# A change to a kernel

A Trainium2 kernel in raw Bass for eight cores. Each change is traced through the code before it is run; then its result is given, and at the end why.

## The inputs

From the reference program:

~~~python
D_MODEL = 1024
BATCH = 16
SEQ = 2048
DEPTH = 2
MEM_TOKENS = 256
HEAD_DIM = 64
MIX_WIDTH = D_MODEL
MLA_WIDTH = MIX_WIDTH // 2
MEM_WIDTH = MIX_WIDTH // 4
CONV_CH = MIX_WIDTH - MLA_WIDTH - MEM_WIDTH
N_MLA_HEADS = MLA_WIDTH // HEAD_DIM
N_MEM_HEADS = MEM_WIDTH // HEAD_DIM
QK_NOPE_DIM = 64
QK_ROPE_DIM = 32
QK_HEAD_DIM = QK_NOPE_DIM + QK_ROPE_DIM
V_HEAD_DIM = HEAD_DIM
Q_LORA_RANK = D_MODEL // 4
KV_LORA_RANK = D_MODEL // 8
CONV_K = 3
IN_SPLITS = (Q_LORA_RANK, KV_LORA_RANK, QK_ROPE_DIM, MEM_WIDTH, CONV_CH, CONV_CH, CONV_CH)
IN_PROJ_WIDTH = sum(IN_SPLITS)
D_FF = 2816
N_EXPERTS = 8
TOP_K = 2
EXPERT_FF = D_FF // TOP_K
N_DENSE = (DEPTH + 1) // 2
N_MOE = DEPTH // 2
Q_BLOCK = 128
ROPE_THETA = 10000.0
EPS = 1e-6
kernel_name = 'hybrid_mla_mem_shortconv_moe'
def setup_inputs(seed: int = 0) -> dict:
    key = jax.random.key(seed)
    ks = jax.random.split(key, 24)
    f32 = jnp.float32
    def nrm(k, shape, fan_in):
        return jax.random.normal(k, shape, f32) * (fan_in ** -0.5)
    def gain(k, shape):
        return 1.0 + 0.02 * jax.random.normal(k, shape, f32)
    L = DEPTH
    return {
        'x': jax.random.normal(ks[0], (BATCH, SEQ, D_MODEL), f32),
        'mem': jax.random.normal(ks[1], (BATCH, MEM_TOKENS, D_MODEL), f32),
        'g_mix': gain(ks[2], (L, D_MODEL)),
        'w_in': nrm(ks[3], (L, D_MODEL, IN_PROJ_WIDTH), D_MODEL),
        'g_q_lat': gain(ks[4], (L, Q_LORA_RANK)),
        'w_q_up': nrm(ks[5], (L, Q_LORA_RANK, N_MLA_HEADS * QK_HEAD_DIM), Q_LORA_RANK),
        'g_kv_lat': gain(ks[6], (L, KV_LORA_RANK)),
        'w_kv_up': nrm(ks[7], (L, KV_LORA_RANK, N_MLA_HEADS * (QK_NOPE_DIM + V_HEAD_DIM)), KV_LORA_RANK),
        'g_q_mla': gain(ks[8], (L, QK_HEAD_DIM)),
        'g_k_mla': gain(ks[9], (L, QK_HEAD_DIM)),
        'g_mem': gain(ks[10], (L, D_MODEL)),
        'w_mem_kv': nrm(ks[11], (L, D_MODEL, 2 * MEM_WIDTH), D_MODEL),
        'g_q_mem': gain(ks[12], (L, HEAD_DIM)),
        'g_k_mem': gain(ks[13], (L, HEAD_DIM)),
        'conv_w': nrm(ks[14], (L, CONV_K, CONV_CH), CONV_K),
        'g_out': gain(ks[15], (L, MIX_WIDTH)),
        'w_out': nrm(ks[16], (L, MIX_WIDTH, D_MODEL), MIX_WIDTH),
        'g_ffn': gain(ks[17], (L, D_MODEL)),
        'w_dense_gu': nrm(ks[18], (N_DENSE, D_MODEL, 2 * D_FF), D_MODEL),
        'w_dense_down': nrm(ks[19], (N_DENSE, D_FF, D_MODEL), D_FF),
        'w_router': nrm(ks[20], (N_MOE, D_MODEL, N_EXPERTS), D_MODEL),
        'w_expert_gu': nrm(ks[21], (N_MOE, N_EXPERTS, D_MODEL, 2 * EXPERT_FF), D_MODEL),
        'w_expert_down': nrm(ks[22], (N_MOE, N_EXPERTS, EXPERT_FF, D_MODEL), EXPERT_FF),
    }
~~~

## The kernel

This version passes the check below. Parts that the changes do not touch are left out, as marked.

~~~python
import math
import numpy as np
import concourse.bass as bass
import concourse.mybir as mybir
from concourse.bass_utils import run_bass_kernel_spmd
F32 = mybir.dt.float32
BF16 = mybir.dt.bfloat16
I32 = mybir.dt.int32
U32 = mybir.dt.uint32
U8 = mybir.dt.uint8
ALU = mybir.AluOpType
AF = mybir.ActivationFunctionType
AX = mybir.AxisListType
NCORES = 8
SEQ_PER_CORE = 2
S = 2048
D = 1024
KC = 8
TB = 512
NTB = S // TB
MEMT = 256
EPS = 1e-6
NH = 8
NMH = 4
EFF = 1408
NJ = EFF // 128
# ... lines 27 to 33 left out
NSL = 4
NOTK = 1
NPC = 88
NXR = 4
NTOK = SEQ_PER_CORE * S
NE = 8
EB = 256
NBLK = 2 * NTOK // EB + NE - 1
REG = NTOK // EB + 1
HROW = 1056
DUMPB = NE * REG
HSROWS = DUMPB * EB
GRPS = ((0, 3), (3, 6), (6, 9), (9, 11))
DGRPS = ((0, 6), (6, 11))
NCOLT = 1 + len(GRPS) + len(DGRPS)
SKIP = 1 << 27
class Op:
    __slots__ = ("q", "sem", "fn", "deps", "qidx", "semidx", "waits", "signal", "sigval", "clock", "inc")
class Prog:
    QUEUES = ("pe", "act", "dve", "pool", "sp")
    NDMA = 12
    def __init__(self):
        self.ops = []
        self.qops = {q: [] for q in self.QUEUES}
# ... lines 58 to 62 left out
    def add(self, q, fn, reads=(), writes=(), dma=False):
        op = Op()
        op.q = q
        op.fn = fn
        op.signal = False
        op.waits = []
        deps = set()
# ... lines 70 to 73 left out
        for k in reads:
            w = self.lastw.get(k)
            if w is not None:
                deps.add(w)
        for k in writes:
            w = self.lastw.get(k)
            if w is not None:
                deps.add(w)
            for r in self.readers.get(k, ()):
                deps.add(r)
        for k in reads:
            self.readers.setdefault(k, []).append(op)
# ... lines 86 to 88 left out
        if dma:
            rr = self.dma_rr.get(q, 0)
            op.sem = "dma_%s_%d" % (q, rr % self.NDMA)
            self.dma_rr[q] = rr + 1
            op.inc = 16
            op.signal = True
            prev = self.last_on_sem.get(op.sem)
            if prev is not None:
                deps.add(prev)
        else:
            op.sem = q
            op.inc = 1
        self.last_on_sem[op.sem] = op
        deps.discard(op)
        op.deps = deps
        op.qidx = len(self.qops[q])
        op.semidx = self.semcount.get(op.sem, 0)
        self.semcount[op.sem] = op.semidx + 1
        self.qops[q].append(op)
        self.ops.append(op)
        return op
    def fence(self, exclude=()):
        for _ in range(2):
            lasts = [o for o in self.last_on_sem.values() if o not in exclude]
            for q in self.QUEUES:
                op = self.add(q, None, (), ())
                for l in lasts:
                    if l is not op:
                        op.deps.add(l)
    def finalize(self):
        clocks = {q: {} for q in self.QUEUES}
        for op in self.ops:
            clk = clocks[op.q]
            need = {}
            for d in op.deps:
                if d.sem == op.q:
# ... lines 125 to 128 left out
                if clk.get(d.sem, -1) >= d.semidx:
                    continue
                cur = need.get(d.sem)
                if cur is None or cur.semidx < d.semidx:
                    need[d.sem] = d
            if need:
                clk = dict(clk)
                for d in need.values():
                    d.signal = True
                    for s, v in d.clock.items():
                        if clk.get(s, -1) < v:
                            clk[s] = v
                    if clk.get(d.sem, -1) < d.semidx:
                        clk[d.sem] = d.semidx
                clocks[op.q] = clk
                op.waits = list(need.values())
            op.clock = clk
        cnt = {}
        for op in self.ops:
# ... lines 148 to 158 stand in the diff
            ins = op.fn(e)
            if op.signal:
                ins.then_inc(sems[op.sem], op.inc)
class PsumPool:
    def __init__(self, n):
        self.free = list(n)
    def alloc(self):
        assert self.free, "psum exhausted"
        return self.free.pop(0)
    def release(self, b):
        self.free.append(b)
class Arena:
    BASE = 8320
    END = 229376
    def __init__(self, nc):
        self.nc = nc
        self.cur = self.BASE
        self.n = 0
        self.off = {}
    def alloc(self, name, shape, dt, at=None):
        nbytes = int(np.prod(shape[1:])) * (2 if dt == BF16 else 4)
        nbytes = (nbytes + 63) // 64 * 64
        if at is None:
            off = self.cur
            self.cur += nbytes
        else:
            off = at
        assert off + nbytes <= self.END, ("sbuf overflow", name, off, nbytes)
        self.n += 1
        self.off[name] = off
        return self.nc.alloc_sbuf_tensor_at("%s_%d" % (name, self.n), list(shape), dt, offset=off)
def build_program(cfg=None):
    cfg = cfg or {}
    nc = bass.Bass("TRN2", target_bir_lowering=False, dynamic_dma_scratch_size=8192)
    for fn, why in ((getattr(nc, "allow_low_precision", None), "bf16 matmul operands, fp32 accumulation"),
                    (getattr(nc, "allow_non_contiguous_dma", None), "weight re-layout")):
        if fn is not None:
            try:
                fn(why)
            except Exception:
                pass
    P = Prog()
    PS = PsumPool(range(3, 8))
    def din(name, shape):
        return nc.dram_tensor(name, list(shape), F32, kind="ExternalInput").ap()
    x_d = din("x", [SEQ_PER_CORE, S, D])
    mem_d = din("mem", [SEQ_PER_CORE, MEMT, D])
    win_d = din("w_in", [2, D, WIN_COLS])
    wq_d = din("w_q", [2, 256, 768])
    wkv_d = din("w_kv", [2, 128, 1024])
    wmem_d = din("w_mem_kv", [2, D, 512])
    wout_d = din("w_out", [2, D, D])
    wdgu_d = din("w_dense_gu", [1, D, 5632])
    wdd_d = din("w_dense_down", [1, 2816, D])
    wr_d = din("w_router", [1, D, 8])
    wegu_d = din("w_expert_gu_t", [NE * EFF, 2048])
    wed_d = din("w_expert_down", [NE * EFF, D])
    grep_d = din("g_rep", [2, 128, 2 * D + 64])
    gains_d = din("gains", [2, 128, NG])
    y_d = nc.dram_tensor("y", [NTOK + 128, D], F32, kind="ExternalOutput").ap()
    hs_d = nc.dram_tensor("hs_rows", [NTOK + 128, HROW], BF16).ap()
    id_d = nc.dram_tensor("slot_ids", [HSROWS, 1], I32).ap()
    id_flat = id_d.rearrange("r f -> (r f)")
    id_u8 = id_d.bitcast(U8).rearrange("r f -> (r f)")
    gub_d = nc.dram_tensor("gu_bf", [NE * EFF, 2048], BF16).ap()
    dnb_d = nc.dram_tensor("dn_bf", [NE * EFF, D], BF16).ap()
    gub_u8 = gub_d.bitcast(U8).rearrange("r f -> (r f)")
    dnb_u8 = dnb_d.bitcast(U8).rearrange("r f -> (r f)")
    rt_d = nc.dram_tensor("rope_rows", [4, 128, 16, 32], BF16).ap()
    xs_d = nc.dram_tensor("xs_rows", [NTOK, D], F32).ap()
# ... lines 229 to 231 left out
    ps = [None, None, None] + [nc.alloc_psum_tensor("psb%d" % i, [128, 512], F32) for i in range(3, 8)]
    def PK(b):
        return "ps%d" % b
    A = Arena(nc)
# ... lines 236 to 250 left out
    rix = [A.alloc("rix%d" % i, [128, 16], U32) for i in range(2)]
    rpos = [A.alloc("rpos%d" % i, [128, 4], I32) for i in range(2)]
    rmask = [A.alloc("rmask%d" % i, [128, 16], BF16) for i in range(2)]
    pidx = A.alloc("pidx", [128, 8], F32)
    rid = A.alloc("rid", [128, NTOK // 128], I32)
    gains = A.alloc("gains", [128, 2, NG], F32)
    gx = A.alloc("gx", [128, 2, 2], F32)
# ... lines 258 to 294 stand in the diff
    oev = [A.alloc("oev%d" % i, [128, TB], F32) for i in range(1)]
    orc = [A.alloc("orc%d" % i, [128, 4], F32) for i in range(2)]
    otk = [A.alloc("otk%d" % i, [128, 4, 768], BF16) for i in range(NOTK)]
    h2T = [A.alloc("h2T%d" % i, [128, KC, 128], BF16) for i in range(2)]
    xT = [A.alloc("xT%d" % i, [128, 4, 128], F32, at=A.off["h2T%d" % i]) for i in range(2)]
    gBf = A.alloc("gBf", [128, D], F32)
    rtab = [A.alloc("rtab%d" % i, [128, 16, 32], BF16) for i in range(4)]
    MIX_END = A.cur
    K0 = A.off["kfT"]
    mssp = A.alloc("mssp", [128, 8], F32)
    MIX_END = A.cur
    def mem_bufs(tag, base):
        tok = A.alloc("memtok" + tag, [128, D], F32, at=base)
# ... lines 308 to 314 left out
    zrow0 = A.alloc("zrow0", [128, HROW], BF16, at=K0 + 41088)
    dmp0 = A.alloc("dmp0", [128, 2, 128, 2], I32, at=K0 + 41088 + 2112)
    itmp = [A.alloc("itmp%d" % i, [128, 16, 16], F32, at=K0 + 8192 + i * 1024) for i in range(3)]
    iint = A.alloc("iint", [128, 16, 16], I32, at=K0 + 8192 + 3 * 1024)
    costb = A.alloc("costb", [128, 16, 16], F32, at=K0 + 32768)
    sintb = A.alloc("sintb", [128, 16, 16], F32, at=K0 + 32768 + 1024)
    gpe2 = A.alloc("gpe2", [128, 2, 64], F32, at=K0 + 32768 + 2048)
    colidx = A.alloc("colidx", [128, 128], F32, at=K0 + 32768 + 2560)
    rtab1 = [A.alloc("rtab1%d" % i, [128, 16, 32], BF16, at=K0 + 36928 + i * 1024) for i in range(4)]
    pos16 = A.alloc("pos16", [128, 16], F32, at=K0 + 8192 + 4 * 1024)
# ... lines 325 to 333 stand in the diff
    ssb = [A.alloc("ssb%d" % i, [128, TB], F32) for i in range(2)]
    dw = [A.alloc("dw%d" % i, [128, NJ, 512], BF16) for i in range(NDW)]
    MB1 = mem_bufs("b", A.cur)
# ... lines 337 to 344 stand in the diff
    sse = [A.alloc("sse%d" % i, [128, EB], F32) for i in range(2)]
    ysb = [A.alloc("ysb%d" % i, [128, D], F32) for i in range(3)]
    wsel = [A.alloc("wsel%d" % i, [128, 2], F32) for i in range(2)]
    wtmp = [A.alloc("wtmp%d" % i, [128, 2, 8], F32) for i in range(2)]
    thr = A.alloc("thr", [128, 8, 16], F32)
    cge = A.alloc("cge", [128, 8, 16], F32)
    csm = A.alloc("csm", [128, 8, 8], F32)
    bi = A.alloc("bi", [128, NBLK], F32)
    bge = A.alloc("bge", [128, NBLK, 8], F32)
    ehot = A.alloc("ehot", [128, NBLK, 8], F32)
    idx = [A.alloc("idx%d" % i, [128, 2], I32) for i in range(4)]
    bsm = A.alloc("bsm", [128, 6, NBLK], F32)
# ... lines 357 to 362 stand in the diff
    def MM(out, lhsT, rhs, start, stop, r, w):
        P.add("pe", lambda e: e.matmul(out, lhsT, rhs, start=start, stop=stop), r, w)
    def TR(out, in_, r, w, idn=None):
        idn = ident[:] if idn is None else idn
        P.add("pe", lambda e: e.transpose(out, in_, idn), r, w)
    load = {"act": 0.0, "dve": 0.0, "pool": 0.0}
# ... lines 369 to 373 left out
    def ACT(out, in_, func, r, w, scale=1.0, bias=0.0, accum=None):
        cost("act", in_)
        if accum is None:
# ... lines 377 to 379 left out
    def TS(out, in0, s1, s2, op0, op1, r, w, q="dve"):
        cost(q, in0)
        if op1 is None:
            P.add(q, lambda e: e.tensor_scalar(out, in0, s1, None, op0), r, w)
        else:
            P.add(q, lambda e: e.tensor_scalar(out, in0, s1, s2, op0, op1), r, w)
# ... lines 386 to 391 left out
    def MEMSET(ap, val, w, q="dve"):
        P.add(q, lambda e: e.memset(ap, val), (), w)
    def CP(out, in_, r, w):
        cost("dve", in_)
        P.add("dve", lambda e: e.tensor_copy(out, in_), r, w)
# ... lines 397 to 399 left out
    def SCAT(out, idx, in_, r, w, add=False):
        off = bass.IndirectOffsetOnAxis(ap=idx, axis=0)
        if add:
            return P.add("pool", lambda e: e.indirect_dma_start(out=out, out_offset=off, in_=in_, in_offset=None,
                                                                compute_op=ALU.add), r, w, dma=True)
        return P.add("pool", lambda e: e.indirect_dma_start(out=out, out_offset=off, in_=in_, in_offset=None),
                     r, w, dma=True)
    nreg = [0]
    def RDMA(out, src, size, ncopy, col, r, w):
        def fn(e):
            nreg[0] += 1
            with e.register("ro%d" % nreg[0]) as rg:
                e.reg_load(rg, col)
                v = e.snap(rg, donate=True).with_bounds(min_val=0, max_val=src.shape[0] - size)
                ap = src[bass.DynSlice(v, size)].rearrange("(s p f) -> p s f", s=ncopy, p=128)
                return e.dma_start(out=out, in_=ap, bounds_check="skip_entire_dma")
        return P.add("sp", fn, r, w, dma=True)
    def DMA(q, out, in_, r, w):
        return P.add(q, lambda e: e.dma_start(out=out, in_=in_), r, w, dma=True)
# ... lines 419 to 423 left out
    def EV(out, in_, r, w, scale=None):
        if load["act"] <= load["dve"]:
            ACT(out, in_, AF.Copy, r, w, scale=1.0 if scale is None else scale)
        elif scale is None:
            CP(out, in_, r, w)
        else:
            TS(out, in_, scale, None, ALU.mult, None, r, w)
    tabops = []
    def emit_init():
# ... lines 433 to 440 left out
        P.add("pool", lambda e: e.iota(base8[:], [[REG * EB, 8]], base=0, channel_multiplier=0,
                                       allow_small_or_imprecise_dtypes=True), (), ["base8"])
        emit_mixer_weights(0)
        DMA("sp", gains[:], gains_d.rearrange("l p g -> p l g"), (), ["gains"])
        DMA("sp", wr_sb[:], wr_d[0].rearrange("(k p) e -> p k e", p=128), (), ["wr_sb"])
        TS(ident[:], colidx[:], pidx[:, 0:1], None, ALU.is_equal, None, ["colidx", "pidx"], ["ident"])
        TS(cmask[:], colidx[:], pidx[:, 0:1], -30000.0, ALU.is_lt, ALU.mult, ["colidx", "pidx"], ["cmask"])
        CP(identb[:], ident[:], ["ident"], ["identb"])
        TS(umat[:], colidx[:], pidx[:, 0:1], None, ALU.is_gt, None, ["colidx", "pidx"], ["umat"])
        MEMSET(onesb[:], 1.0, ["onesb"])
        MEMSET(macc[:], 0.0, ["macc"])
        MEMSET(epsc[:], EPS, ["epsc"])
        MEMSET(ones256[:], 1.0 / 256, ["ones256"])
        MEMSET(ones128[:], 1.0 / 128, ["ones128"])
        MEMSET(blk64[:], 0.0, ["blk64"])
        MEMSET(blk64[0:64, 0:64], 1.0 / 64, ["blk64"])
        MEMSET(blk64[64:128, 64:128], 1.0 / 64, ["blk64"])
        DMA("sp", gpe2[:], grep_d[:, :, 2 * D:2 * D + 64].rearrange("l p g -> p l g"), (), ["gpe"])
    def emit_rope_tables():
        two_pi = 2.0 * math.pi
        def reduce_sin(dst, shift):
# ... lines 462 to 464 left out
            TS(itmp[1][:], itmp[1][:], shift, None, ALU.add, None, ["itmp1"], ["itmp1"])
            TS(itmp[2][:], itmp[1][:], 1.0 / two_pi, None, ALU.mult, None, ["itmp1"], ["itmp2"])
            CP(iint[:], itmp[2][:], ["itmp2"], ["iint"])
            CP(itmp[2][:], iint[:], ["iint"], ["itmp2"])
            STT(itmp[1][:], itmp[2][:], -two_pi, itmp[1][:], ALU.mult, ALU.add, ["itmp2", "itmp1"], ["itmp1"])
            TS(itmp[2][:], itmp[1][:], math.pi, -two_pi, ALU.is_gt, ALU.mult, ["itmp1"], ["itmp2"])
            TT(itmp[1][:], itmp[1][:], itmp[2][:], ALU.add, ["itmp1", "itmp2"], ["itmp1"])
            TS(itmp[2][:], itmp[1][:], -math.pi, two_pi, ALU.is_lt, ALU.mult, ["itmp1"], ["itmp2"])
# ... lines 473 to 477 left out
        for l in (0, 1):
            tb, nm = (rtab, "rtab") if l == 0 else (rtab1, "rtab1")
            for qi, off in enumerate((0, 32)):
                CG, SG = tb[2 * qi], tb[2 * qi + 1]
                g0 = gpe2[:, l, off:off + 16].unsqueeze(1).to_broadcast([128, 16, 16])
                g1 = gpe2[:, l, off + 16:off + 32].unsqueeze(1).to_broadcast([128, 16, 16])
# ... lines 484 to 487 left out
        for i in range(4):
            tabops.append(DMA("pool", rt_d[i], rtab1[i][:], [("rtab1", i)], ["rt_d"]))
        MEMSET(zrow0[:], 0.0, ["zrow0"], q="pool")
        tabops.append(DMA("pool", hs_d[NTOK:NTOK + 128, :], zrow0[:], ["zrow0"], [("hrow", NTOK // 128)]))
        P.add("pool", lambda e: e.iota(dmp0[:], [[0, 2], [1, 128], [0, 2]], base=NTOK, channel_multiplier=0), (), ["dmp0"])
        n = HSROWS // 512
        tabops.append(DMA("pool", id_flat.rearrange("(p n) -> p n", p=n), dmp0[0:n].rearrange("p a b c -> p (a b c)"),
                          ["dmp0"], ["idfill"]))
        P.add("pool", lambda e: e.iota(rid[:], [[128, NTOK // 128]], base=0, channel_multiplier=1), (), ["rid"])
        sc_mla = 1.0 / math.sqrt(96.0)
        sc_mem = 1.0 / math.sqrt(64.0)
        for l in range(2):
            MEMSET(gx[64:96, l, 0:1], sc_mla, ["gx"])
# ... lines 501 to 504 left out
    def emit_precast(i):
        r0, r1 = i * 128, (i + 1) * 128
        for q_, dst, src, key in (("pool", gub_d, wegu_d, "gub"), ("pool", dnb_d, wed_d, "dnb")):
            op = DMA(q_, dst[r0:r1, :], src[r0:r1, :], (), [(key, i)])
            if last_act[0] is not None:
                op.deps.add(last_act[0])
    HG_KEYS = [("HT", t_) for t_ in range(NTB)] + [("gu", i_) for i_ in range(4)]
    def emit_mixer_weights(l, prefetch=False):
        ex = HG_KEYS if prefetch else []
        DMA("pool", w_in[:], win_d[l].rearrange("(k p) n -> p k n", p=128), (), ["w_in"] + [("w_in", k) for k in range(KC)] + ex)
        DMA("pool", w_q[:], wq_d[l].rearrange("(k p) n -> p k n", p=128), (), ["w_q"] + ex)
# ... lines 516 to 595 left out
    NT = SEQ_PER_CORE * NTB
# ... lines 597 to 832 left out
        it = {}
        for nm, fn, n in (("A", itA, 4), ("B", itB, 4), ("C", itC, 3), ("Z", itZ, 4), ("D", itD, 4), ("K", itK, 4),
                          ("Eq", itEq, 4), ("Ek", itEk, 4), ("U", itU, 2), ("V", itV, 2), ("W", itW, 2)):
# ... lines 836 to 842 left out
    def out_items(l, g):
# ... lines 844 to 939 left out
        def itR(j0):
# ... lines 941 to 984 left out
            pos = R[:, 96:112].rearrange("p (j b) -> p j b", j=2)
# ... lines 986 to 1000 left out
        it = {}
        for nm, fn, n in (("ON", itON, 4), ("OT", itOT, 3), ("O", itO, 4)):
# ... lines 1003 to 1024 left out
    def arrange(l, og, pg, split=False):
        it = {}
# ... lines 1027 to 1040 left out
        for p_ in parts:
            lst_ = []
            for tag in p_.split():
                if tag == "nop":
                    lst_.append((tag, nop()))
                elif tag in it:
                    lst_.append((tag, it.pop(tag)))
            out.append(lst_)
        assert not it, list(it)
        return out
    class Sched:
        def __init__(self, items, pre=0):
            self.pre = pre
            self.items = list(items)
            self.n = len(self.items)
# ... lines 1056 to 1062 left out
        def step(self):
            self.advance()
            nx = self.items.pop(0)
            if next(nx, "END") != "END":
                self.act.append(nx)
# ... lines 1068 to 1074 left out
    def chunks_of(g):
        s, t = g // NTB, g % NTB
        out = []
        for h in range(NH):
            lst_ = [(g - t + kb // 4, kb % 4, 0) for kb in range(4 * t)]
            lst_ += [(g, 0, 0), (g, 1, 128), (g, 3, 384), (g, 2, 256)]
            for i, (gk, kb, q0) in enumerate(lst_):
                out.append(dict(kind="mla", h=h, slot=gk % NSL, kb=kb, q0=q0, n=TB - q0, first=i == 0,
                                last=i == len(lst_) - 1, diag=gk == g))
        for h in range(NMH):
            for kb in range(2):
                out.append(dict(kind="mem", h=h, slot=0, kb=kb, q0=0, n=TB, first=kb == 0, last=kb == 1, diag=False))
        return out
    def groups_of(g):
# ... lines 1089 to 1091 left out
        while i < len(ch):
            cap = 1024 if len(groups) % 2 == 0 else 512
            pos = 0
            grp = []
            while i < len(ch) and pos + ch[i]["n"] <= cap and pos % 512 + ch[i]["n"] <= 512:
                c = dict(ch[i])
                c["pos"] = pos
                pos += c["n"]
                grp.append(c)
                i += 1
            groups.append((grp, pos))
# ... lines 1103 to 1105 left out
    def attention(l, g, side):
# ... lines 1107 to 1110 left out
        ng = len(groups)
# ... lines 1112 to 1115 left out
        def front(i):
# ... lines 1117 to 1121 left out
            used = set()
            for c in grp:
                h, pos, n = c["h"], c["pos"], c["n"]
                bk = sk[pos // 512]
                used.add(bk)
                if c["kind"] == "mla":
                    MM(S_[:, pos:pos + n], kfT[0:96, c["slot"], h, c["kb"] * 128:(c["kb"] + 1) * 128],
                       qT[p][0:96, h, c["q0"]:TB], True, not c["diag"],
                       [("kfT", c["slot"], c["kb"])] + [("qT", p, j) for j in range(c["q0"] // 128, 4)], [bk])
                    if c["diag"]:
                        MM(S_[:, pos:pos + 128], identb[:], cmask[:], False, True, ["identb", "cmask"], [bk])
                else:
                    cc, r0 = h // 2, (h % 2) * 64
                    MM(S_[:, pos:pos + n], kmT[s][r0:r0 + 64, cc, c["kb"] * 128:(c["kb"] + 1) * 128],
                       qmT[r0:r0 + 64, cc, :], True, True, [("kmT", s), "qmT"], [bk])
            ACT(PT[:, 0:tot], S_[:, 0:tot], AF.Exp, sorted(used), [pk])
            last_act[0] = P.ops[-1]
        def back(i):
# ... lines 1140 to 1144 left out
            for c in grp:
                hk = (c["kind"], c["h"])
                h, pos, n, q0 = c["h"], c["pos"], c["n"], c["q0"]
# ... lines 1148 to 1150 left out
                if c["kind"] == "mla":
                    MM(ps[b][0:65, q0:TB], Vaug[:, c["slot"] * 4 + c["kb"], h, :], PT[:, pos:pos + n], c["first"], c["last"],
                       [("Vaug", c["slot"], c["kb"]), "Vone", pk], [PK(b)])
                    col = h * 64
                else:
                    MM(ps[b][0:65, :], vmaug[s][:, c["kb"], h, :], PT[:, pos:pos + n], c["first"], c["last"],
                       [("vm", s), ("vm1", s), pk], [PK(b)])
                    col = 512 + h * 64
                if c["last"]:
# ... lines 1160 to 1166 left out
                    def fin(ov=ov, ok=ok, rc=rc, col=col):
# ... lines 1168 to 1175 left out
                        P.add("dve", lambda e, o=rc[:], i_=v[:, :, 64]: e.reciprocal(o, i_), [PK(bb)], [rck])
# ... lines 1177 to 1179 left out
                    deferred.append([2, fin])
# ... lines 1181 to 1187 left out
        for i in range(ng):
            front(i)
            if i >= LA:
                back(i - LA)
            side.upto((side.n * (i + 1)) // ng)
            tick()
        for i in range(max(0, ng - LA), ng):
            back(i)
            tick()
        while deferred:
# ... lines 1198 to 1203 stand in the diff
            while True:
                n0 = len(P.ops)
                end = next(it, "END") == "END"
                memops.extend(P.ops[n0:])
                if end:
                    break
                yield
    def lasts_of(ops):
        lasts = {}
        for o in ops:
            lasts[o.sem] = o
        return list(lasts.values())
    def setup_item():
        n0 = len(P.ops)
        emit_rope_tables()
        guard[0] = lasts_of(P.ops[n0:]) + tabops
# ... lines 1220 to 1222 left out
    def vone_item():
        MEMSET(Vaug[:, :, :, 64:65], 1.0, ["Vone"], q="pool")
        P.ops[-1].deps.update(guard[0])
        return
        yield
    def emit_mixer_layer(l):
# ... lines 1229 to 1231 left out
        for g in range(NT):
            if g + 1 < NT:
                order.append(("p", g + 1))
            if g > 0:
                order.append(("o", g - 1))
        order.append(("o", NT - 1))
        for kind, g in order:
            for j in range(4):
                uses.append(xsrc(l, g, j))
        for _ in range(NXR - 1):
# ... lines 1242 to 1245 left out
        for tag, x_ in start_items[0] + start_items[1]:
            if tag == "C0" and l == 0:
                opening.append(setup_item())
            if tag == "Z0":
                opening.append(vone_item())
            if tag == "B2" and l == 0:
                opening.append(mem_l0())
            opening.append(x_)
        PS.free = [3, 4, 5, 6, 7]
        Sched(opening).drain()
        assert len(PS.free) == 5
        PS.free = [5, 6, 7]
        if l == 0:
            guard[0] = guard[0] + lasts_of(memops)
        for g in range(NT):
            if g == NTB:
                guard[0] = []
            split = g + 1 < NT and (g + 1) % NTB == 0 and NSL == NTB
            parts = arrange(l, g - 1 if g > 0 else None, g + 1 if g + 1 < NT else None, split)
            items = parts[0]
            post = [x_ for _, x_ in parts[1]] if len(parts) > 1 else []
            lo = (l * NT + g) * NPC // (2 * NT)
            hi = (l * NT + g + 1) * NPC // (2 * NT)
            for n_, i in enumerate(range(lo, hi)):
                def pc(i=i):
                    emit_precast(i)
                    yield
# ... lines 1273 to 1284 stand in the diff
        P.add("pool", lambda e: e.iota(bi[:], [[1, NBLK]], base=0, channel_multiplier=0,
                                       allow_small_or_imprecise_dtypes=True), (), ["bi"])
        K = ["csm"]
        bC = PS.alloc()
        MM(ps[bC][:, 0:8], onesb[:], macc[:], True, True, ["onesb", "macc"], [PK(bC)])
        CP(csm[:, 0, :], ps[bC][:, 0:8], [PK(bC)], K)
        PS.release(bC)
# ... lines 1292 to 1294 left out
        for i, sh in enumerate((1, 2, 4)):
            dst = 2 + i
            CP(csm[:, dst, 0:sh], csm[:, src, 0:sh], K, K)
# ... lines 1298 to 1301 left out
        TT(bge[:], bi[:].unsqueeze(2).to_broadcast([128, NBLK, 8]),
           csm[:, 4, :].unsqueeze(1).to_broadcast([128, NBLK, 8]), ALU.is_ge, K + ["bi"], ["bge"])
        B = ["bsm"]
        RSUM(bsm[:, 0, :], bge[:], ["bge"], B)
        TT(ehot[:], iota8[:].unsqueeze(1).to_broadcast([128, NBLK, 8]),
           bsm[:, 0, :].unsqueeze(2).to_broadcast([128, NBLK, 8]), ALU.is_equal, B + ["iota8"], ["ehot"])
        TT(bge[:], ehot[:], csm[:, 6, :].unsqueeze(1).to_broadcast([128, NBLK, 8]), ALU.mult, K + ["ehot"], ["bge"])
        RSUM(bsm[:, 1, :], bge[:], ["bge"], B)
        TT(bsm[:, 2, :], bsm[:, 1, :], bi[:], ALU.add, B + ["bi"], B)
        TS(bsm[:, 3, :], bsm[:, 0, :], 7.5, None, ALU.is_gt, None, B, B)
# ... lines 1312 to 1318 stand in the diff
        STT(bsm[:, 2, :], bsm[:, 5, :], float(EFF * 2048), bsm[:, 4, :], ALU.mult, ALU.add, B, B)
        for i, (a, b_) in enumerate(GRPS):
            TS(tabf[:, :, 1 + i], bsm[:, 1, :], float(a * 128 * 4096), None, ALU.add, None, B, ["tabf"])
        for i, (a, b_) in enumerate(DGRPS):
            TS(tabf[:, :, 1 + len(GRPS) + i], bsm[:, 2, :], float(a * 128 * 2048), None, ALU.add, None, B, ["tabf"])
        CP(tabi[:], tabf[:], ["tabf"], ["tabi"])
    def emit_experts():
        IDS = [("ids", g, c) for g in range(NTOK // 128) for c in range(2)] + ["idfill"]
        HRW = [("hrow", g) for g in range(NTOK // 128 + 1)]
        GUB = [("gub", i_) for i_ in range(NPC)]
        DNB = [("dnb", i_) for i_ in range(NPC)]
        outs = []
        Y0 = [("y0", g) for g in range(NTOK // 128)]
        def load(b):
            w2 = b % 2
            for i, (a, b_) in enumerate(GRPS):
                RDMA(GU[w2][:, a:b_, :].bitcast(U8), gub_u8, (b_ - a) * 128 * 4096, b_ - a, tabi[0:1, b, 1 + i:2 + i],
                     ["tabi"] + GUB, [("GU", w2, i)])
            for i, (a, b_) in enumerate(DGRPS):
                c = 1 + len(GRPS) + i
                RDMA(DN[w2][:, a:b_, :].bitcast(U8), dnb_u8, (b_ - a) * 128 * 2048, b_ - a, tabi[0:1, b, c:c + 1],
                     ["tabi"] + DNB, [("DN", w2, i)])
        def loadh(b):
            h3, i4 = b % 3, b % 4
            def fn(e):
                nreg[0] += 1
                with e.register("ro%d" % nreg[0]) as rg:
                    e.reg_load(rg, tab0[0:1, b:b + 1])
                    v = e.snap(rg, donate=True).with_bounds(min_val=0, max_val=(HSROWS - EB) * 4)
                    return e.dma_start(out=idx[i4][:].bitcast(U8),
                                       in_=id_u8[bass.DynSlice(v, EB * 4)].rearrange("(p s) -> p s", p=128))
            P.add("act", fn, ["tab0"] + IDS, [("idx", i4)], dma=True)
            for s_ in range(2):
                off = bass.IndirectOffsetOnAxis(ap=idx[i4][:, s_:s_ + 1], axis=0)
                P.add("pool", lambda e, s_=s_, off=off: e.indirect_dma_start(out=hb[h3][:, s_, :].bitcast(U32), out_offset=None, in_=hs_d.bitcast(U32),
                                                                             in_offset=off),
                      [("idx", i4)] + HRW, [("hb", h3, s_)], dma=True)
        def transp(b):
            h3, p2 = b % 3, b % 2
            for q in range(2):
                bT = PS.alloc()
                pv = ps[bT][:].bitcast(BF16)
                for ki in range(4):
                    k = q * 4 + ki
                    for s_ in range(2):
                        o = ki * EB + s_ * 128
                        P.add("pe", lambda e, o=pv[:, o:o + 128], i=hb[h3][:, s_, k * 128:(k + 1) * 128]:
                              e.transpose(o, i, identb[:]), [("hb", h3, s_), "identb"], [PK(bT)])
                TT(hTe[p2][:, q * 4:(q + 1) * 4, :], pv.rearrange("p (k t) -> p k t", k=4),
                   gains[:, 1, G_FFN + q * 4:G_FFN + (q + 1) * 4].unsqueeze(2).to_broadcast([128, 4, EB]), ALU.mult,
                   [PK(bT), "gains"], [("hTe", p2, q)])
                PS.release(bT)
            TT(wtmp[p2][:], hb[h3][:, :, D:D + 16].bitcast(F32),
# ... lines 1372 to 1375 left out
        loadh(1)
        load(0)
        load(1)
        transp(0)
        yi = 0
        for b in range(NBLK):
# ... lines 1382 to 1387 stand in the diff
                for half in range(2):
                    for k in range(KC):
                        MM(ps[bg][:, half * EB:(half + 1) * EB], GU[p2][:, j, k * 256 + half * 128:k * 256 + half * 128 + 128],
                           hTe[p2][:, k, :], k == 0, k == KC - 1, [("GU", p2, gi), ("hTe", p2, k // 4)], [PK(bg)])
                si = j % 2
                ACT(sse[si][:], ps[bg][:, 0:EB], AF.Silu, [PK(bg)], [("sse", si)])
                TT(Ae[p2][:, j, :], sse[si][:], ps[bg][:, EB:2 * EB], ALU.mult, [("sse", si), PK(bg)], [("Ae", p2, j)])
                PS.release(bg)
            if b + 1 < NBLK:
                transp(b + 1)
            for s_ in range(2):
                y3 = yi % 3
                yi += 1
                for half in range(2):
                    bO = PS.alloc()
                    for j in range(NJ):
                        gi = next(i for i, (a, b_) in enumerate(DGRPS) if a <= j < b_)
                        MM(ps[bO][:], Ae[p2][:, j, s_ * 128:(s_ + 1) * 128], DN[p2][:, j, half * 512:(half + 1) * 512],
                           j == 0, j == NJ - 1, [("Ae", p2, j), ("DN", p2, gi)], [PK(bO)])
                    dst = ysb[y3][:, half * 512:(half + 1) * 512]
                    if half == 0:
                        ACT(dst, ps[bO][:], AF.Copy, [PK(bO), ("wsel", p2)], [("ysb", y3)], scale=wsel[p2][:, s_:s_ + 1])
                    else:
                        TS(dst, ps[bO][:], wsel[p2][:, s_:s_ + 1], None, ALU.mult, None, [PK(bO), ("wsel", p2)],
                           [("ysb", y3)])
# ... lines 1413 to 1423 stand in the diff
        wgu = wdgu_d[0]
        ui, j = (i // NJ) % 2, i % NJ
        gc0, uc0 = ui * EFF, 2816 + ui * EFF
        sl = i % NGU
        for o, c0 in ((0, gc0), (128, uc0)):
# ... lines 1429 to 1435 stand in the diff
            deps.update(P.readers.get(k, ()))
        n0 = len(P.ops)
        load_gu(0)
        load_gu(1)
        load_ht(0, 0)
        load_ht(0, 1)
        for o in P.ops[n0:]:
            o.deps.update(deps)
    gun = [2]
    def emit_ffn(s, prefetch_l=None, side=None):
# ... lines 1446 to 1448 left out
        for ui in range(2):
            gc0, uc0, dr0 = ui * EFF, 2816 + ui * EFF, ui * EFF
            for j in range(NJ):
                i = (s * 2 + ui) * NJ + j
                sl = i % NGU
# ... lines 1454 to 1456 left out
                if ui == 0 and 2 <= j < 10:
                    for b in range(2 * (j - 2), 2 * (j - 2) + 2):
                        row = s * S + b * 128
                        op = DMA("sp", XF[:, b, :], xs_d[row:row + 128, :], [("xs", row // 128)], [("XF", b, 0), ("XF", b, 1)])
                        op.deps.add(P.qops["act"][-1])
                if side is not None:
                    next(side, None)
                if j == NJ - 3:
                    for half in range(2):
                        DMA("pool", dw[half][:], wd[dr0:dr0 + EFF, half * 512:(half + 1) * 512]
                            .rearrange("(j p) n -> p j n", p=128), (), [("dw", half)])
                for t in range(NTB):
                    if t == 2 and side is not None:
                        next(side, None)
# ... lines 1471 to 1480 stand in the diff
                    PS.release(bg)
                    TT(ABUF[:, j, t * TB:(t + 1) * TB], ssb[si][:], ps[bu][:], ALU.mult, [("ssb", si), PK(bu)],
                       [("A", j, t)])
                    PS.release(bu)
            if prefetch_l is not None and ui == 1:
                emit_mixer_weights(prefetch_l, prefetch=True)
            for half in range(2):
                hs = slice(half * 512, (half + 1) * 512)
                for b in range(16):
                    bo = PS.alloc()
                    for j in range(NJ):
                        MM(ps[bo][:], ABUF[:, j, b * 128:(b + 1) * 128], dw[half][:, j, :], j == 0, j == NJ - 1,
# ... lines 1493 to 1495 left out
                    if ui == 1 and half == 1:
                        row = s * S + b * 128
                        DMA("sp", xs_d[row:row + 128, :], XF[:, b, :], [("XF", b, 0), ("XF", b, 1)], [("xs", row // 128)])
# ... lines 1499 to 1510 left out
    P.fence()
    PS.free = [5, 6, 7]
    for k in range(KC):
        TS(wrg[:, k, :], wr_sb[:, k, :], gcol(1, G_FFN + k), None, ALU.mult, None, ["wr_sb", "gains"], ["wrg"])
# ... lines 1515 to 1519 left out
    for o in out_dmas:
        fin.deps.add(o)
    P.finalize()
    sem_names = list(P.semcount.keys())
    import contextlib
    with contextlib.ExitStack() as st:
        sems = {nm: st.enter_context(nc.semaphore("s_" + nm)) for nm in sem_names}
# ... lines 1527 to 1533 stand in the diff
        @block.vector
        def _(e):
            P.replay("dve", e, sems)
        @block.gpsimd
        def _(e):
            P.replay("pool", e, sems)
        @block.sync
        def _(e):
            P.replay("sp", e, sems)
    return nc, P
def prep_weights(inp):
    f = lambda a: np.ascontiguousarray(np.asarray(a, dtype=np.float32))
    wq = f(inp["w_q_up"]).reshape(2, 256, NH, 96)
    w_q = np.concatenate([wq[..., 0:64].reshape(2, 256, 512), wq[..., 64:96].reshape(2, 256, 256)], axis=2)
    wkv = f(inp["w_kv_up"]).reshape(2, 128, NH, 128)
    w_kv = np.concatenate([wkv[..., 0:64].reshape(2, 128, 512), wkv[..., 64:128].reshape(2, 128, 512)], axis=2)
    G = np.zeros((2, 128, NG), np.float32)
    R = np.zeros((2, 128, 2 * D + 64), np.float32)
    for l in range(2):
# ... lines 1553 to 1569 left out
        R[l, :, 0:D] = np.asarray(inp["g_mix"][l], np.float32)[None, :]
        R[l, :, D:2 * D] = np.asarray(inp["g_ffn"][l], np.float32)[None, :]
        R[l, :, 2 * D:2 * D + 32] = gq[None, 64:96]
        R[l, :, 2 * D + 32:2 * D + 64] = gk[None, 64:96]
    wr = f(inp["w_router"])
    return {
        "w_in": f(inp["w_in"]),
        "w_q": np.ascontiguousarray(w_q),
        "w_kv": np.ascontiguousarray(w_kv),
        "w_mem_kv": f(inp["w_mem_kv"]),
        "w_out": f(inp["w_out"]),
# ... lines 1581 to 1583 left out
        "w_expert_gu_t": np.ascontiguousarray(
            f(inp["w_expert_gu"])[0].reshape(NE, KC, 128, 2, NJ, 128).transpose(0, 4, 2, 1, 3, 5).reshape(NE * EFF, 2048)),
        "w_expert_down": f(inp["w_expert_down"])[0].reshape(NE * EFF, D),
# ... lines 1587 to 1590 left out
def kernel(**inputs):
# ... lines 1592 to 1598 left out
    for c in range(NCORES):
# ... lines 1600 to 1602 left out
        in_maps.append(m)
    res = run_bass_kernel_spmd(nc, in_maps, core_ids=list(range(NCORES)))
    out = np.concatenate([np.asarray(r["y"], np.float32)[:NTOK].reshape(SEQ_PER_CORE, S, D) for r in res.results], axis=0)
    return out
~~~

## The check

Each version is built for the chip and then run in the instruction-level simulator with its race detector on. The run must end, and the outputs must be finite and agree with the reference within bounds. A version can fail by a data race, a semaphore race, a deadlock, NaN or inf, wrong values, a read of memory that it has not written, or a refusal by the build. The simulator fills memory that was never written with NaN and refuses most reads of bytes that still belong to an earlier tile.

## Change 1, to the kernel above

~~~diff
--- before.py
+++ after.py
@@ -148,11 +148,11 @@
             if op.signal:
                 cnt[op.sem] = cnt.get(op.sem, 0) + op.inc
                 op.sigval = cnt[op.sem]
-    def replay(self, q, e, sems):
-        for op in self.qops[q]:
+    def replay(self, q, e, sems, a=0, b=None, idle=False):
+        for op in self.qops[q][a:b]:
             for d in op.waits:
                 e.wait_ge(sems[d.sem], d.sigval)
-            if op.fn is None:
+            if op.fn is None or idle:
                 if op.signal:
                     e.nop(nofuse=True).then_inc(sems[op.sem], op.inc)
                 continue
@@ -258,37 +258,40 @@
     kmT = [A.alloc("kmT%d" % i, [128, 2, MEMT], BF16) for i in range(2)]
     vmaug = [A.alloc("vmaug%d" % i, [128, 2, NMH, 65], BF16) for i in range(2)]
     PERS_END = A.cur
+    w_out = A.alloc("w_out", [128, KC, D], BF16)
+    DEAD0 = A.cur
     w_in = A.alloc("w_in", [128, KC, WIN_COLS], BF16)
     w_q = A.alloc("w_q", [128, 2, 768], BF16)
     w_kv = A.alloc("w_kv", [128, 1024], BF16)
-    w_out = A.alloc("w_out", [128, KC, D], BF16)
     MW_END = A.cur
-    kfT = A.alloc("kfT", [96, NSL, NH, TB], BF16)
-    Vaug = A.alloc("Vaug", [128, NSL * 4, NH, 65], BF16)
-    qT = [A.alloc("qT%d" % i, [96, NH, TB], BF16) for i in range(2)]
-    qmT = A.alloc("qmT", [128, 2, TB], BF16)
     hT = A.alloc("hT", [128, KC, TB], BF16)
-    oT = A.alloc("oT", [128, 6, TB], BF16)
-    xr = [A.alloc("xr%d" % i, [128, D], F32) for i in range(NXR)]
-    hr = [A.alloc("hr%d" % i, [128, HROW], BF16) for i in range(3)]
+    qT = [A.alloc("qT0", [96, NH, TB], BF16)]
     qlT = A.alloc("qlT", [128, 2, TB], BF16)
     kvT = A.alloc("kvT", [128, TB], BF16)
     sql = A.alloc("sql", [128, 3, TB], BF16)
-    sqr = [A.alloc("sqr%d" % i, [128, TB], BF16) for i in range(3)]
     qmt = [A.alloc("qmt%d" % i, [128, 256], BF16) for i in range(4)]
     qtk = [A.alloc("qtk%d" % i, [128, NH, 96], BF16) for i in range(2)]
     ktk = [A.alloc("ktk%d" % i, [128, NH, 96], BF16) for i in range(2)]
     qpe = [A.alloc("qpe%d" % i, [128, NH, 32], F32) for i in range(2)]
     rb = A.alloc("rb", [128, NH, 32], F32)
+    cu = A.alloc("cu", [128, TB], F32)
+    vb = A.alloc("vb", [128, TB + 4], F32)
+    cy = A.alloc("cy", [128, 2, TB], F32)
+    DEAD1 = A.cur
+    kfT = A.alloc("kfT", [96, NSL, NH, TB], BF16)
+    Vaug = A.alloc("Vaug", [128, NSL * 4, NH, 65], BF16)
+    qT.append(A.alloc("qT1", [96, NH, TB], BF16))
+    qmT = A.alloc("qmT", [128, 2, TB], BF16)
+    oT = A.alloc("oT", [128, 6, TB], BF16)
+    xr = [A.alloc("xr%d" % i, [128, D], F32) for i in range(NXR)]
+    hr = [A.alloc("hr%d" % i, [128, HROW], BF16) for i in range(3)]
+    sqr = [A.alloc("sqr%d" % i, [128, TB], BF16) for i in range(3)]
     kpe = A.alloc("kpe", [128, 4, 32], F32)
     kb_ = A.alloc("kb", [128, 32], F32)
     st = [A.alloc("st%d" % i, [128, 32], F32) for i in range(8)]
     acz = [A.alloc("acz%d" % i, [128, 16], F32) for i in range(2)]
     lst = [A.alloc("lst%d" % i, [128, 4, 8], F32) for i in range(2)]
-    cu = A.alloc("cu", [128, TB], F32)
-    vb = A.alloc("vb", [128, TB + 4], F32)
     vcar = A.alloc("vcar", [128, 2, 2], F32)
-    cy = A.alloc("cy", [128, 2, TB], F32)
     ocn = [A.alloc("ocn%d" % i, [128, 2, TB], BF16) for i in range(2)]
     PTA = [A.alloc("PTA%d" % i, [128, 2 * TB], BF16) for i in range(2)]
     PTB = [A.alloc("PTB%d" % i, [128, TB], BF16) for i in range(2)]
@@ -325,9 +328,11 @@
     inv16 = A.alloc("inv16", [128, 16], F32, at=K0 + 8192 + 4 * 1024 + 64)
     A.cur = PERS_END
     NGU, NDW = 4, 2
-    gu = [A.alloc("gu%d" % i, [128, KC, 256], BF16) for i in range(2)]
+    gu23 = [A.alloc("gu%d" % i, [128, KC, 256], BF16) for i in (2, 3)]
     HT = A.alloc("HT", [128, 16, KC, 128], BF16)
-    gu += [A.alloc("gu%d" % i, [128, KC, 256], BF16) for i in range(2, NGU)]
+    assert A.off["HT"] + 8192 >= DEAD0
+    gu = [A.alloc("gu%d" % i, [128, KC, 256], BF16) for i in (0, 1)] + gu23
+    HP = (4, 8, 12, 0)
     assert A.cur >= MW_END, "prefetched mixer weights must lie inside HT+gu"
     XF = A.alloc("XF", [128, 16, D], F32)
     ABUF = A.alloc("ABUF", [128, NJ, S], BF16)
@@ -337,8 +342,13 @@
     FFN_END = A.cur + 16448
     assert FFN_END <= Arena.END
     A.cur = PERS_END
-    GU = [A.alloc("GU%d" % i, [128, NJ, 2048], BF16) for i in range(2)]
-    DN = [A.alloc("DN%d" % i, [128, NJ, D], BF16) for i in range(2)]
+    A.cur = DEAD0
+    GU = [A.alloc("GU0", [128, NJ, 2048], BF16)]
+    DN = [A.alloc("DN0", [128, NJ, D], BF16)]
+    assert A.cur <= DEAD1
+    A.cur = DEAD1
+    GU.append(A.alloc("GU1", [128, NJ, 2048], BF16))
+    DN.append(A.alloc("DN1", [128, NJ, D], BF16))
     hb = [A.alloc("hb%d" % i, [128, 2, HROW], BF16) for i in range(3)]
     hTe = [A.alloc("hTe%d" % i, [128, KC, EB], BF16) for i in range(2)]
     Ae = [A.alloc("Ae%d" % i, [128, NJ, EB], BF16) for i in range(2)]
@@ -357,6 +367,7 @@
     tabf = A.alloc("tabf", [128, NBLK, NCOLT], F32)
     tabi = A.alloc("tabi", [128, NBLK, NCOLT], I32)
     tab0 = A.alloc("tab0", [128, NBLK], I32)
+    tabu = A.alloc("tabu", [128, NBLK], I32)
     MOE_END = A.cur
     if cfg.get("verbose"):
         print("SBUF: pers_end", PERS_END, "mix_end", MIX_END, "ffn_end", FFN_END, "moe_end", MOE_END, "limit", Arena.END)
@@ -1198,6 +1209,10 @@
             tick()
         side.drain()
     memops = []
+    pre_ops = []
+    preg = [None]
+    skips = {}
+    SURE = 2 * NTOK // EB
     def mem_l0():
         for s_ in range(SEQ_PER_CORE):
             it = mem_path(s_, 0, MB0)
@@ -1273,12 +1288,32 @@
                 items.insert(len(items) * (n_ + 1) // (hi - lo + 1) + n_, ("pc", pc()))
             if l == 0 and g == NT - 1:
                 ffn_preload()
+            if l == 1 and g == NT - 1:
+                deps = [o for o in lasts_of(P.ops) if not o.sem.startswith("dma_")]
+                n_ = len(items)
+                for i in range(len(GRPS) + len(DGRPS)):
+                    def pl(i=i):
+                        w_preload(i, deps)
+                        yield
+                    items.insert(n_ * (i + 3) // 10 + i, ("pl", pl()))
             pre = 1 + max([i for i, (tag, _) in enumerate(items) if tag == "OT2"], default=-1)
             attention(l, g, Sched([x_ for _, x_ in items], pre))
             if post:
                 Sched(post).drain()
         Sched([x_ for _, x_ in arrange(l, NT - 1, None)[0]]).drain()
-        P.fence()
+        P.fence(exclude=set(pre_ops))
+    def w_preload(i, deps):
+        ng = len(GRPS)
+        if i < ng:
+            a, b_ = GRPS[i]
+            op = DMA("act", GU[0][:, a:b_, :], gub_d[a * 128:b_ * 128, :].rearrange("(s p) f -> p s f", p=128),
+                     [("gub", i_) for i_ in range(a, b_)], [("GU", 0, i)])
+        else:
+            a, b_ = DGRPS[i - ng]
+            op = DMA("act", DN[0][:, a:b_, :], dnb_d[a * 128:b_ * 128, :].rearrange("(s p) f -> p s f", p=128),
+                     [("dnb", i_) for i_ in range(a, b_)], [("DN", 0, i - ng)])
+        op.deps.update(deps)
+        pre_ops.append(op)
     def emit_tables():
         P.add("pool", lambda e: e.iota(thr[:], [[0, 8], [EB, 16]], base=0, channel_multiplier=0,
                                        allow_small_or_imprecise_dtypes=True), (), ["thr"])
@@ -1312,7 +1347,9 @@
         TT(bsm[:, 5, :], bsm[:, 0, :], bsm[:, 3, :], ALU.subtract, B, B)
         TS(tabf[:, :, 0], bsm[:, 2, :], float(EB * 4), None, ALU.mult, None, B, ["tabf"])
         CP(tab0[:], tabf[:, :, 0], ["tabf"], ["tab0"])
-        MEMSET(bsm[:, 4, 0:2], 0.0, B)
+        CP(tabu[:], bsm[:, 3, :], B, ["tabu"])
+        MEMSET(bsm[:, 4, 1:2], 0.0, B)
+        TS(bsm[:, 4, 0:1], bsm[:, 5, 0:1], 0.5, None, ALU.is_lt, None, B, B)
         TT(bsm[:, 4, 2:NBLK], bsm[:, 5, 2:NBLK], bsm[:, 5, 0:NBLK - 2], ALU.is_equal, B, B)
         TS(bsm[:, 4, :], bsm[:, 4, :], float(SKIP), None, ALU.mult, None, B, B)
         STT(bsm[:, 1, :], bsm[:, 5, :], float(EFF * 4096), bsm[:, 4, :], ALU.mult, ALU.add, B, B)
@@ -1382,6 +1419,10 @@
             p2, i4 = b % 2, b % 4
             if b + 2 < NBLK:
                 loadh(b + 2)
+            q0 = None
+            if b >= SURE:
+                P.add("pe", lambda e, b=b: e.reg_load(preg[0], tabu[0:1, b:b + 1]), ["tabu"], ())
+                q0 = len(P.qops["pe"])
             for j in range(NJ):
                 gi = next(i for i, (a, b_) in enumerate(GRPS) if a <= j < b_)
                 bg = PS.alloc()
@@ -1413,11 +1454,13 @@
                     PS.release(bO)
                 outs.append(SCAT(y_d, idx[i4][:, s_:s_ + 1], ysb[y3][:], [("idx", i4), ("ysb", y3)] + Y0, ["y"],
                                  add=True))
+            if q0 is not None:
+                skips[q0] = len(P.qops["pe"])
             if b + 2 < NBLK:
                 load(b + 2)
         return outs
     def load_ht(s, t, ex=()):
-        DMA("act", HT[:, 4 * t:4 * t + 4].rearrange("p b k t -> p b (k t)"),
+        DMA("act", HT[:, HP[t]:HP[t] + 4].rearrange("p b k t -> p b (k t)"),
             h2_d[s, 4 * t:4 * t + 4].rearrange("b p k t -> p b (k t)"),
             [("h2", s, b) for b in range(4 * t, 4 * t + 4)], [("HT", t)] + list(ex))
     def load_gu(i, ex=()):
@@ -1429,7 +1472,7 @@
             DMA("pool", gu[sl][:, :, o:o + 128],
                 wgu[:, c0 + j * 128: c0 + (j + 1) * 128].rearrange("(k p) n -> p k n", p=128), (), [("gu", sl)] + list(ex))
     def ffn_preload():
-        MW = ["w_q", "w_kv", "w_in"] + [("w_in", k) for k in range(KC)]
+        MW = ["w_q", "w_kv", "w_in"] + [("w_in", k) for k in range(KC)] + [("hT", j) for j in range(4)]
         deps = set()
         for k in MW:
             deps.add(P.lastw[k])
@@ -1471,10 +1514,10 @@
                     bg = PS.alloc()
                     bu = PS.alloc()
                     for k in range(KC):
-                        MM(ps[bg][:], gu[sl][:, k, 0:128], HT[:, 4 * t:4 * t + 4, k, :], k == 0, k == KC - 1,
+                        MM(ps[bg][:], gu[sl][:, k, 0:128], HT[:, HP[t]:HP[t] + 4, k, :], k == 0, k == KC - 1,
                            [("gu", sl), ("HT", t)], [PK(bg)])
                     for k in range(KC):
-                        MM(ps[bu][:], gu[sl][:, k, 128:256], HT[:, 4 * t:4 * t + 4, k, :], k == 0, k == KC - 1,
+                        MM(ps[bu][:], gu[sl][:, k, 128:256], HT[:, HP[t]:HP[t] + 4, k, :], k == 0, k == KC - 1,
                            [("gu", sl), ("HT", t)], [PK(bu)])
                     si = (j * NTB + t) % 2
                     ACT(ssb[si][:], ps[bg][:], AF.Silu, [PK(bg)], [("ssb", si)])
@@ -1527,7 +1570,17 @@
         block = st.enter_context(nc.Block())
         @block.tensor
         def _(e):
-            P.replay("pe", e, sems)
+            with e.register("unused") as rg:
+                preg[0] = rg
+                pos = 0
+                for q0 in sorted(skips):
+                    P.replay("pe", e, sems, pos, q0)
+                    pos = skips[q0]
+                    with e.If_eq(rg, 0):
+                        P.replay("pe", e, sems, q0, pos)
+                    with e.Else():
+                        P.replay("pe", e, sems, q0, pos, idle=True)
+                P.replay("pe", e, sems, pos, None)
         @block.scalar
         def _(e):
             P.replay("act", e, sems)
~~~

### Trace

1. The hunks in order.
- `replay` gains a range `a:b` and an `idle` flag that turns operations into waits plus a `nop` increment.
- The SBUF order changes: `w_out` first, then DEAD0..DEAD1 (`w_in` to `cy`), then `kfT` and the rest.
- FFN: `gu2/gu3` come before `HT`, `gu0/gu1` after it, and HT positions go through `HP = (4, 8, 12, 0)`.
- MoE: `GU0`, `DN0` at DEAD0, `GU1`, `DN1` at DEAD1; a new `tabu`.
- New names `pre_ops`, `preg`, `skips`, `SURE`.
- `w_preload`: six ACT-queue DMAs during the last attention; the fence excludes them.
- `emit_tables`: block 0 is skipped when its expert is 0; `tabu` is the unused flag.
- Expert loop: PE `reg_load` and skip ranges from block 32.
- `load_ht` and the FFN matmuls use `HP`; `ffn_preload` adds the `hT` keys.
- The PE body uses `If_eq` / `Else`.

2. Does expert 0 fit in the dead region? The width is 256+128+32+256+768 = 1440, so `w_in` is 23040 bytes. Then `w_q` 3072, `w_kv` 2048, `hT` 8192, `qT0` 8192, `qlT` 2048, `kvT` 1024, `sql` 3072, `qmt` 2048, `qtk` 3072, `ktk` 3072, `qpe` 2048, `rb` 1024, `cu` 2048, `vb` 2112, `cy` 4096. The sum is 70208. `GU0` is 45056 and `DN0` 22528, together 67584. `assert A.cur <= DEAD1` holds.

3. Total space. DEAD1 is PERS_END + 86592. With `GU1/DN1` it is 154176, then `hb` 12672, `hTe` 8192, `Ae` 11264, `sse` 2048, `ysb` 12288: 200640. The small tables, `tabu` included, add 8192: 208832. The mixer layout, a pure reordering, sums to 86592 + 124608 = 211200 or more above PERS_END, and it fitted before. MoE is smaller, so it fits as well.

4. FFN aliases. `gu23` takes +0..8192 from PERS_END, HT +8192..40960, `gu0/gu1` +40960..49152. DEAD0 is +16384, so `A.off["HT"] + 8192 >= DEAD0` holds with equality. MW_END is +44544, below 49152. The preload writes HP[0]=4 (+16384..24576) and HP[1]=8 (+24576..32768), both in `w_in`. `gu0/gu1` are DEAD0+24576..32768: `w_q`, `w_kv` and part of `hT` (28160..36352). The added `("hT", j)` keys cover that last part. The writer lines of `hT` are left out, so the key spelling cannot be confirmed. `w_out`, still live, lies under `gu2/gu3` and HP[3], which this function does not load. Load and both matmuls use the same `HP[t]`.

5. Setup scratch relative to K0: `rtab1` ends at 41024, `dmp0` at 45248. `kfT` is 32768 and `Vaug` 16640, still adjacent, so these aliases are as before. The base of MB0 is in left-out lines.

6. Does the preload overwrite live data? It is issued in attention(1, 7), which reads `qT[p]`; with p following the parity of g that is `qT1`, above DEAD1. No item for g+1 exists, and `qmT`, `oT`, `w_out`, `sqr`, `ocn` are outside the region. `deps` holds the last operation of every compute queue, so earlier readers of `hT`, `qT0`, `cy` are ordered first. The out items' bodies are mostly left out; no printed line of them reads a dead buffer.

7. Source and layout: `gub` rows 0..1407 are casts 0..10, while at l=1, g=7 the casts are 15*88/16 = 82 to 87. The read keys order the preload after the casts. `"(s p) f -> p s f"` agrees with `"(s p f) -> p s f"` of `RDMA`.

8. Does excluding the preload from the fence lose an ordering? `load(0)` writes `("GU", 0, i)` and `("DN", 0, i)`, so it depends on the preload through `lastw`, and PE waits on that load. An older ACT DMA on the same semaphore is chained through `prev`. Its data is consumed under keys. No printed store remains unordered.

9. The block 0 skip: `bsm[:, 5, 0:1] < 0.5` gives 1 only for expert 0. If expert 0 has no tokens, block 0 has expert 1 or more and is loaded. Column 1 stays 0, so `GU1` is loaded. Block 2 compares with block 0, whose slot holds that expert either way. SKIP plus the largest offset, about 1.7e8, is a multiple of large powers of two and exact in fp32.

10. Skip ranges. NBLK = 32+7 = 39, SURE = 32. At least 8192/256 = 32 blocks are used, so blocks 0..31 always run. `tabu` is `bsm[:, 3, :]`, 1 when the count exceeds 7.5, and it is monotone in b. `q0` is taken after the `reg_load`, so the load is outside the branch and waits for the copy to `tabu`. For b=32 the range covers the gate matmuls, `transp(33)` and the down matmuls. If 32 is unused, 33 is too, so skipping `transp(33)` hides nothing needed. At b=38 there is no further transpose.

11. Counts in the idle path: every wait is repeated and each `op.signal` gives one increment of `op.inc`, so both branches end with equal `pe` counts. No deadlock follows.

12. What do ACT and DVE read in an unused block? Stale banks. As fp32 these hold matmul results, or pairs of bf16 from transposes, both finite. `wsel` is 0 because `ehot` is all zero for an unused block, so `ysb` is 0 and, where a slot still holds its fill id, the scatter goes to dump rows past NTOK; elsewhere it adds 0. In a stale `transp(b+1)`, however, fp32 bits are viewed as bf16, and low halves can have an all-ones exponent. NaN may enter `hTe`. Its only reader is the gate matmul of b+1, which is skipped. `Ae` is read only by skipped matmuls. No output receives it; the PSUM banks have all been written long before.

13. Could an idle `nop` increment overtake a matmul? The last group of the final used block signals `pe` on its matmul. The first idle operations wait for a bank freed some groups ago, for `hTe` and for weights, none of which needs the last down group. The Trainium skill's PSUM page says a sequencer `nop` waits only for dispatch of earlier instructions. So on silicon the count could be met early. Step 11 therefore balances totals but does not prove order. Whether the branch drains the engine is not stated, nor does the printed code show how the PE `nop` of the passing fences is ordered against PE (lines 125 to 128 are left out).

14. Operands: `reg_load` on PE reads one int32 in SBUF, and `tabu` is I32. The register is rewritten only after both branches close. Its `fn` result is used only if signalled, and nothing later reads a key it writes. The Trainium skill does not say more of register loads on PE.

15. Weighing. Space, aliases, keys and skip logic close. The real doubt is step 13, a semaphore race between the last real matmuls and the first idle increments, possible rather than certain; next are the NaN of step 12, which stops in `hTe`, and the unseen readers of dead buffers. The riskiest new write is the preload into DEAD0, closed by `op.deps.update(deps)` and by `qT1` lying above DEAD1. The forecast is a pass with moderate confidence.

Verdict before the run: it passes the check (chance of passing: 64 in 100).

### Result

The version failed with a semaphore race.

~~~text
SemaphoreRace: PE (I-27734) increments semaphore 116:s_pe from 3442 to 3443 and is not ordered after Activation (I-35609)'s wait for it >= 3438, which can be met by PE (I-27387) (incremented it to 3438) and also by this update: on hardware the wait may pass after either.
~~~

## Trying a fix

Step 13 found this: I-27734 is likely an idle `nop` raising `s_pe` to 3443, I-27387 an earlier down-projection matmul reaching 3438, the count for Activation's I-35609. Each idle increment must first wait for every earlier count.

~~~diff
--- before.py
+++ after.py
@@ -155,4 +155,6 @@
             if op.fn is None or idle:
                 if op.signal:
+                    if idle:
+                        e.wait_ge(sems[op.sem], op.sigval - op.inc)
                     e.nop(nofuse=True).then_inc(sems[op.sem], op.inc)
                 continue
~~~

Waiting for `op.sigval - op.inc` puts each idle increment after all counted before it, the last real matmuls included. Those counts come from earlier operations in the PE queue, so the wait cannot deadlock, and totals stay equal in both arms. No space changes. The remaining risk is a second fault the race hid: NaN in stale banks, or an unseen reader of the dead region. A pass is likely. Chance of passing: 77 in 100.

The patched version produced NaN or inf.

~~~text
NonfiniteError: psb6 has 67 nan elements, 0.051116943359375%
~~~

### A second try, on top of the first

The race is gone; NaN that it hid now shows. In the message, `psb6` names the bank, and 67 elements at 0.0511 percent make 131072, that is 128 by 1024: a bank viewed as bf16, as `pv` in `transp` views it. The range set by `skips[q0] = len(P.qops["pe"])` spans the gate matmuls, `transp(b + 1)` and the down matmuls. In an unused block PE skips the transposes, but DVE still reads `pv` over stale fp32 results, whose low halves can be NaN patterns. Step 12 saw this, yet judged by the readers of `hTe`; the read itself fails. `hb` is still gathered, so running the transposes supplies proper bf16. Splitting the range around them keeps both matmul groups skipped; the other stale reads are fp32.

~~~diff
--- before.py
+++ after.py
@@ -1437,6 +1437,10 @@
                 TT(Ae[p2][:, j, :], sse[si][:], ps[bg][:, EB:2 * EB], ALU.mult, [("sse", si), PK(bg)], [("Ae", p2, j)])
                 PS.release(bg)
+            if q0 is not None:
+                skips[q0] = len(P.qops["pe"])
             if b + 1 < NBLK:
                 transp(b + 1)
+            if q0 is not None:
+                q0 = len(P.qops["pe"])
             for s_ in range(2):
                 y3 = yi % 3
~~~

Every `transp` now writes its whole bank before DVE reads it as bf16, from rows the passing kernel also transposed. Gate and down banks are read as fp32, where pairs of finite bf16 stay finite. The register keeps its flag for the second branch, and the idle wait orders its increments after the transposes. At block 38 the gap between the ranges is empty, which `replay` accepts. Remaining risks are the added branches and the unseen readers of the dead region. Chance of passing: 82 in 100.

The patched version passed the check.

The passing run confirms that `e.wait_ge(sems[op.sem], op.sigval - op.inc)` ends the race and that a real `transp(b + 1)` ends the NaN; the patched version was not run on a chip. The race is cured. The NaN would have gone only into `hTe`, whose printed readers are skipped too, so the second try meets the check's refusal of the read rather than a wrong output on a chip. Given up: skipping those transposes, and idle counts running beside unfinished matmuls. The `fence` operations on PE use the same `nop` without such a wait; their order rests on the waits that `fence` gives them for the last operations of the other queues.

## Why change 1 failed

The deciding rule comes from the Trainium skill's PSUM page: a sequencer nop waits for earlier instructions to be dispatched, not completed. Before the change each of these counts rode on a matmul, which raises it on completion and in program order. An increment that a wait did not count is safe when it is ordered after that wait or after the increments that the wait counted; the idle one was ordered after neither.

The second fault's rule: a skipped producer leaves its readers running, so under this check what ACT and DVE find must be finite in the dtype they read, even where no output receives it. Matmul results kept as fp32 need not be finite as bf16.

A chip would be exposed to the race too: an early count can release Activation to read a PSUM bank a matmul still writes, giving wrong data or a `PSUM_COLLISION`. Not run on a chip.

The trace in hindsight. Step 13 found the mechanism and quoted the right rule, but step 15 ranked it only "possible rather than certain" and forecast a pass. Step 13 had said that none of the first idle waits needs the last down group. That should have settled the forecast, since a detector asks for an order, not for likely timing. Step 11's "No deadlock follows" is sound but says nothing of order.

Step 12 foresaw the NaN and let it pass because "No output receives it"; the first try's run stopped on the bank itself. Step 10's "skipping `transp(33)` hides nothing needed" is false for this check, because DVE still reads the bank that the transposes would have filled; so step 15 was wrong that the skip logic closes. The patched version no longer skips `transp(b + 1)`. Step 12's "`ysb` is 0" still matters there, because the idle gate and down groups still leave stale banks to be read as fp32.

Step 9 says SKIP plus offset is exact in fp32 without giving the arithmetic: 2^27 plus up to 7*1408*4096 plus group offsets, all multiples of 2^18, is below 2^28, so the claim holds. The largest sum is about 1.79e8, not the 1.7e8 that step 9 gives.

To carry over. When a branch replaces engine instructions by sequencer nops that increment the same semaphore, check that each such increment is ordered after every wait that it could help to meet, or after the increments which that wait counts; equal totals do not order them. Waiting in the arm for every earlier count, as here, is one way. Check also what the readers that still run will find where the skipped instructions would have written.
